# A change to a kernel

A Trainium2 kernel in raw Bass. Each change is traced through the code before it is run; then its result is given, and at the end why.

## The inputs

From the reference program:

~~~python
D_MODEL = 1024
BATCH = 1
SEQ = 256
DEPTH = 1
CHUNK = 64
Q_BLOCK = 128
SSM_WIDTH = D_MODEL // 2
SSM_GROUP = 16
SSM_GROUPS = SSM_WIDTH // SSM_GROUP
SSM_STATE = 64
ATT_HEADS = 4
ATT_SUB_DIM = 64
ATT_V_DIM = 2 * ATT_SUB_DIM
ATT_QK_WIDTH = ATT_HEADS * 2 * ATT_SUB_DIM
ATT_V_WIDTH = ATT_HEADS * ATT_V_DIM
IN_WIDTH = SSM_WIDTH + 2 * ATT_QK_WIDTH + ATT_V_WIDTH + 2 * D_MODEL
N_EXPERTS = 32
TOP_K = 4
D_EXPERT = D_MODEL
SWIGLU_ALPHA = 1.702
SWIGLU_LIMIT = 7.0
MOE_BLOCK = 256
RMS_EPS = 1e-6
kernel_name = "hybrid_s5_diffattn_moe_block"
~~~

The reference program's inputs, by name, type and shape:

~~~text
x: float32 [1, 256, 1024]
norm1_g: float32 [1, 1024]
w_in: float32 [1, 1024, 4096]
b_gate: float32 [1, 2048]
ssm_a_re: float32 [1, 32, 64]
ssm_a_im: float32 [1, 32, 64]
ssm_log_dt: float32 [1, 32]
ssm_b_re: float32 [1, 32, 64, 16]
ssm_b_im: float32 [1, 32, 64, 16]
ssm_c_re: float32 [1, 32, 16, 64]
ssm_c_im: float32 [1, 32, 16, 64]
ssm_d: float32 [1, 512]
ssm_w_glu: float32 [1, 512, 512]
ssm_b_glu: float32 [1, 512]
q_norm_g: float32 [1, 64]
k_norm_g: float32 [1, 64]
lambda_q1: float32 [1, 64]
lambda_k1: float32 [1, 64]
lambda_q2: float32 [1, 64]
lambda_k2: float32 [1, 64]
subln_g: float32 [1, 128]
w_proj_ssm: float32 [1, 512, 1024]
w_proj_att: float32 [1, 512, 1024]
w_out: float32 [1, 1024, 1024]
norm2_g: float32 [1, 1024]
w_router: float32 [1, 1024, 32]
b_router: float32 [1, 32]
w_up: float32 [1, 32, 1024, 2048]
b_up: float32 [1, 32, 2048]
w_down: float32 [1, 32, 1024, 1024]
b_down: float32 [1, 32, 1024]
~~~

## The kernel

This version passes the check below. Parts that the changes do not touch are left out, as marked.

~~~python
import math
from contextlib import ExitStack
import concourse.bass as bass
from concourse import mybir
ALU = mybir.AluOpType
ACT = mybir.ActivationFunctionType
F32 = mybir.dt.float32
I32 = mybir.dt.int32
U32 = mybir.dt.uint32
AX = mybir.AxisListType.X
P = 128
D = 1024
TOK = 256
TT = TOK // P
KT = D // P
G, PS, H = 32, 64, 16
GG = G // 2
S = G * H
L = P // H
NC = TOK // L
HEADS, SUB = 4, 64
AW = HEADS * 2 * SUB
WIN = S + 3 * AW + 2 * D
CHUNK = 64
E, TOPK = 32, 4
SLOTS = 64
EXTRA = TOK * TOPK // (SLOTS + 1)
TURN = E // 2
ALPHA, LIMIT, EPS = 1.702, 7.0, 1e-6
LAMBDA_INIT = 0.8 - 0.6 * math.exp(0.0)
BIG = 1e30
ROUND = 1.5 * 2.0 ** 23
# ... lines 33 to 35 left out
PIECE = 256
PIECES = 25
LC = 3 * E
RING = 3
SEMS = """diag scale_ps ident a_in c_in b_in vec_in d_in lam_in dve_step pool_step x_sq x_var x_rs xn xT_ps xT dt aT_in
# ... lines 41 to 47 left out
def mixer_and_experts(nc, a, out):
    ctx = ExitStack()
    with ctx:
        KB = 256
        arena = ctx.enter_context(nc.sbuf_tensor("arena", [P, 207 * KB], F32))
        u_dram = nc.dram_tensor("u_scratch", (TOK, S), F32, kind="Internal").ap()
        table_dram = nc.dram_tensor("table_scratch", (P, 3), I32, kind="Internal").ap()
        def at(kb, *dims):
            n = 1
            for d in dims:
                n *= d
            o = int(kb * KB)
            v = arena[:, o:o + n]
            names = "abcd"[:len(dims)]
            if len(dims) > 1:
                v = v.rearrange(f"p ({' '.join(names)}) -> p {' '.join(names)}",
                                **{k: d for k, d in zip(names, dims)})
            return v
        UT, DT = KT // 2, KT // 4
        SHARED = UT - 2
        ORDER = (SHARED, *range(SHARED), SHARED + 1)
        ORDER_0 = (0, 2, 1, 3)
        ORDER_LAST = (*range(SHARED, UT), *range(SHARED))
# ... lines 71 to 73 left out
        CW = 9 * H
        CR = at(0, GG, 2, CW)
        CI = at(18, GG, 2, CW)
        WR = at(36, GG, P)
        WI = at(44, GG, P)
        KK = at(36, 4, 2, P)
        WIN_M = at(52, GG, 2, P)
        MM = at(68, G, P)
        tA = at(68, GG, 9, H)
        tB = at(172, GG, 9, H)
        U = at(84, 8, 4, NC)
# ... lines 85 to 90 left out
        hx = at(96, TT, D)
# ... lines 92 to 113 left out
        mixT = at(144, KT, TOK)
# ... lines 115 to 135 left out
        small = at(205.0625, 496)
        def sm(o, *dims):
            n = 1
            for d in dims:
                n *= d
            v = small[:, o:o + n]
            names = "abc"[:len(dims)]
            if len(dims) > 1:
                v = v.rearrange(f"p ({' '.join(names)}) -> p {' '.join(names)}",
                                **{k: d for k, d in zip(names, dims)})
            return v
        g1 = sm(0, KT)
        bgate = sm(8, 16)
        bglu = sm(24, 4)
        xs = sm(28, TT)
        xs2 = sm(290 + 160, TT, 2)
        xr = sm(30, TT)
        iop = sm(32, 1)
        lamv = sm(33, 8)
        subg = sm(41, 1)
        qg = sm(42, 1)
        kg = sm(43, 1)
        dts = sm(44, 2)
        pa = sm(48, 4, GG)
        tr = sm(112, 6, GG)
        mg = sm(208, 2, GG)
        qv = sm(240, 2, TT, 8)
        smx = sm(272, 2, 2)
        nmx = sm(276, 2, 2)
        rsum = sm(280, 2, 2)
        rinv = sm(284, 2, 2)
        warm = sm(288, 1)
        hv = sm(454, TT)
        hrs = sm(456, TT)
        g2 = sm(458, KT)
        g2_rows = sm(466, KT)
        e8r, e8i = sm(290, GG), sm(306, GG)
        cfr, cfi = sm(322, GG), sm(338, GG)
        t16 = [sm(354 + 16 * i, GG) for i in range(6)]
        natA = at(158, 4, P)
        lamrow = at(198, 4, SUB)
        hT = at(152, KT, P)
        def part(tile, n):
            return tile.rearrange("p (r n j) -> p n r j", r=4, n=2)[:, n]
        bup = at(156, 512)
        bsel = at(158, SLOTS)
        bdn = at(194, 512)
        xg = at(192, KT, SLOTS)
        glu_t = at(136, 4 * P)
# ... lines 185 to 206 left out
        before = at(204.5, E)
        tabf = at(204.625, 16)
        gwT = at(148, TOK)
        h_junk = at(198, 512)
# ... lines 211 to 215 left out
        B = [ctx.enter_context(nc.psum_tensor(f"bank{i}", [P, 512], F32)) for i in range(8)]
        s = {n: ctx.enter_context(nc.semaphore(n)) for n in SEMS}
        x_in = [ctx.enter_context(nc.semaphore(f"x{t}_in")) for t in range(TT)]
        last_in = ctx.enter_context(nc.semaphore("last_piece_in"))
        slot_in = [ctx.enter_context(nc.semaphore(f"slot{i}_in")) for i in range(RING)]
        up_in = [[ctx.enter_context(nc.semaphore(f"up{i}_in")) for i in range(UT)]] * 2
        up_in[1] = up_in[0][:SHARED] + [ctx.enter_context(nc.semaphore(f"up{i}_in_odd")) for i in range(SHARED, UT)]
        dn_in = [[ctx.enter_context(nc.semaphore(f"dn{i}_in_{parity}")) for i in range(DT)]
                 for parity in ("even", "odd")]
        piece_used = ctx.enter_context(nc.semaphore("piece_used"))
        bup_in = ctx.enter_context(nc.semaphore("bup_in"))
        def slot_of(i):
            return last_piece if i == PIECES - 1 else stream[i % RING]
        def halves(i):
            return slot_of(i).rearrange("p a b -> p (a b)").rearrange("p (k n) -> p k n", k=4)
        def piece(i):
# ... lines 232 to 255 left out
        def pv(i):
            return stream[i % RING].rearrange("p a b -> p (a b)").rearrange("p (q n) -> p q n", q=4)
        w_up, w_dn, b_up = a["w_up"][0], a["w_down"][0], a["b_up"][0]
        pairs = [(gg, g2) for gg in range(GG) for g2 in range(2)]
        def probs(u, sub):
            return prob[:, u % 2, :].rearrange("p (s k) -> p s k", s=2)[:, sub, 0:P * (u % 2 + 1)]
        block = ctx.enter_context(nc.Block())
        @block.sync
        def _(sp):
            def load_up_tile(b, e, parity, j):
                sp.dma_start(up_w[parity][j],
                             w_up[bass.ds(e, 1), 2 * P * j:2 * P * (j + 1), :]
                             .rearrange("o (p r) (h n) -> p (o r) h n", r=2, h=2)).then_inc(up_in[parity][j], 16)
            def load_dn(b, e, parity, j):
                sp.dma_start(dn_w[parity][j],
                             w_dn[bass.ds(e, 1), 4 * P * j:4 * P * (j + 1), :]
                             .rearrange("o (p r) n -> p (o r) n", p=P)).then_inc(dn_in[parity][j], 16)
            for t in range(TT):
                sp.dma_start(hx[:, t, :], a["x"][0, P * t:P * t + P, :]).then_inc(x_in[t], 16)
            for dst, src in piece(0):
                sp.dma_start(dst, src).then_inc(slot_in[0], 16)
# ... lines 277 to 331 left out
                    sp.wait_ge(s["yT_ps"], 2)
                for k in ups_after.get(i, ()):
                    load_up_tile(0, 0, 0, k)
                for j in downs_after.get(i, ()):
                    load_dn(0, 0, 0, j)
            sp.wait_ge(s["mixed"], 4)
            load_up_tile(1, 1, 1, SHARED + 1)
            load_dn(1, 1, 1, 0)
            sp.wait_ge(s["out_ps"], 3)
            for q in range(4):
                sp.dma_start(bup[E * q:E * q + E], b_up[:, 512 * q:512 * q + 512]).then_inc(bup_in, 16)
            load_dn(1, 1, 1, 1)
            sp.wait_ge(s["out_ps"], 4)
            load_up_tile(1, 1, 1, SHARED)
            def load_up(b, e, parity, order=ORDER):
                for k in range(SHARED):
                    sp.wait_ge(s["up_used"], UT * b - UT + order.index(k) + 1)
                    load_up_tile(b, e, parity, k)
            def load_ahead(b, e, parity):
                sp.wait_ge(s["up_used"], UT * b - UT)
                for k in range(SHARED, UT):
                    load_up_tile(b, e, parity, k)
            def load_downs(b, e, parity):
                for j in range(DT):
                    sp.wait_ge(s["dn_used"], DT * b - 2 * DT + j + 1)
                    load_dn(b, e, parity, j)
            def expert_of(b):
                return sp.value_load(table_row[0:1, bass.ds(3 * b, 1)], min_val=0, max_val=E - 1)
            for r in range(2):
                if r == 0:
                    sp.wait_ge(s["row_used"], 1)
                else:
                    sp.wait_ge(s["up_used"], 1)
                sp.dma_start(up_w[1][0][:, r], w_up[1, 0:2 * P, :].rearrange("(p r) (h n) -> r p h n", r=2, h=2)[r])\
                    .then_inc(up_in[1][0], 16)
            for nth, j in enumerate(ORDER_0[1:]):
                sp.wait_ge(s["up_used"], nth + 2)
                if j < SHARED:
                    load_up_tile(1, 1, 1, j)
                else:
                    load_up_tile(2, 2, 0, j)
            load_downs(2, 2, 0)
# ... lines 374 to 399 left out
            for t in range(TT):
                for n in range(2):
                    sp.wait_ge(s["fin"], 2 * t + n + 1)
                    sp.dma_start(out[0, P * t:P * t + P, 512 * n:512 * n + 512],
                                 hx[:, t, 512 * n:512 * n + 512]).then_inc(s["fin_out"], 16)
            sp.wait_ge(s["fin_out"], 64)
        @block.gpsimd
        def _(pool):
            steps = [0]
            def link(ins):
                steps[0] += 1
                ins.then_inc(s["pool_step"], 1)
                pool.wait_ge(s["pool_step"], steps[0])
# ... lines 413 to 489 left out
        def _(pe):
            def piece_arrived(i):
                if i == PIECES - 1:
                    pe.wait_ge(last_in, 16)
                    return
                pe.wait_ge(slot_in[i % RING], 16 * sum(len(piece(j)) for j in range(i % RING, i + 1, RING)))
            def transposes(jobs):
                for dst, src in jobs:
                    last = pe.transpose(dst, src, ident[0:src.shape[0], 0:src.shape[0]])
                return last
# ... lines 500 to 507 left out
            def z_piece(i, tokens, bank, t):
                piece_arrived(i)
                for k in range(4):
                    last = pe.matmul(B[bank][:, :], tokens[:, 4 * (i % 2) + k, P * t:P * t + P],
                                     halves(i)[:, k, :], start=(i % 2 == 0 and k == 0),
                                     stop=(i % 2 == 1 and k == 3))
                if t == TT - 1:
                    last.then_inc(piece_used, 1)
# ... lines 516 to 536 left out
            def gate_tile(n):
                i = 8 + n // 2
                piece_arrived(i)
                if n < 2:
                    pe.wait_ge(s["u_sb"], n + 1)
                else:
                    pe.wait_ge(s["gate_sb"], n - 1)
                for k in range(KT):
                    last = pe.matmul(B[n % 2][:, 0:TOK], slot_of(i)[:, k, P * (n % 2):P * (n % 2) + P],
                                     xnT[:, k, :], start=(k == 0), stop=(k == KT - 1))
                last.then_inc(s["gate_ps"] if n % 2 == 0 else piece_used, 1)
            for n in (0, 1):
                gate_tile(n)
# ... lines 550 to 557 left out
            def turn_qk(src, after):
                for t in range(TT):
                    if after:
                        pe.wait_ge(s["qkT"], t + 1)
                    transposes([(B[2 + t][:, P * h:P * h + P], src[:, t, P * h:P * h + P])
                                for h in range(HEADS)]).then_inc(s["qkT_ps"], 1)
# ... lines 564 to 603 left out
                    def o(q):
                        return B[6 + slot // 2][32 * q:32 * q + 32, 256 * (slot % 2):256 * (slot % 2) + 256]
# ... lines 606 to 618 left out
            def turn_y():
                pe.wait_ge(s["y_sb"], 4)
                for t in range(L):
                    last = transposes([(B[6 + t // 4][:, P * (t % 4):P * (t % 4) + P],
                                        Y_sb[:, t].rearrange("p a b h -> p (a b h)"))])
                    if t % 4 == 3:
                        last.then_inc(s["yT_ps"], 1)
            units = [(h, t) for h in range(HEADS) for t in range(TT)]
            def scores(u):
                h, t = units[u]
                if u < 2:
                    pe.wait_ge(s["qkT"], 4)
                else:
                    pe.wait_ge(s["w_sb"], u - 1)
                for sub in range(2):
                    last = pe.matmul(B[2 + u % 2][:, TOK * sub:TOK * sub + P * (t + 1)],
                                     qz[:, sub, h, P * t:P * t + P], kz[:, sub, h, 0:P * (t + 1)],
                                     start=True, stop=True)
                last.then_inc(s["score"], 1)
            def turn_w(u):
                h, t = units[u]
                pe.wait_ge(s["wt"], u + 1)
                transposes([(B[2 + u % 2][:, P * j:P * j + P], wmix[:, u % 2, P * j:P * j + P])
                            for j in range(t + 1)]).then_inc(s["w_ps"], 1)
            def values(u):
                h, t = units[u]
                pe.wait_ge(s["w_sb"], u + 1)
                if u == 0:
                    pe.wait_ge(s["s_prev"], 1)
                for j in range(t + 1):
                    last = pe.matmul(B[4 + h // 2][:, TOK * (h % 2) + P * t:TOK * (h % 2) + P * t + P],
                                     v_tm[:, j, P * h:P * h + P], wTs[:, u % 2, j, :],
                                     start=(j == 0), stop=(j == t))
                last.then_inc(s["oT_ps"], 1)
            def glu():
                pe.wait_ge(s["wg"], 1)
                pe.wait_ge(s["yT"], 2)
                for q2 in range(4):
                    for q in range(4):
                        last = pe.matmul(B[q2 // 2][:, TOK * (q2 % 2):TOK * (q2 % 2) + TOK],
                                         wg[:, q, q2, :],
                                         yT[:, q, :], start=(q == 0), stop=(q == 3))
                    if q2 == 1:
                        last.then_inc(s["glu_ps"], 1)
                last.then_inc(piece_used, 1)
# ... lines 664 to 685 left out
            for n in range(KT):
# ... lines 687 to 698 left out
                if n % 4 == 3:
                    last.then_inc(piece_used, 1)
                elif n % 2 == 1:
                    last.then_inc(s["ps_ssm"], 1)
            pe.wait_ge(s["oT"], 1)
            for n in range(KT):
# ... lines 705 to 710 left out
                if n % 4 == 3:
                    last.then_inc(piece_used, 1)
                elif n % 2 == 1:
                    last.then_inc(s["ps_att"], 1)
            pe.wait_ge(s["mixed"], 4)
            def up_bias(b, banks=(0, 1)):
                pe.wait_ge(bup_in, 64)
                pe.wait_ge(s["bsel"], b + 1)
                for n in banks:
                    for h in range(2):
                        rows = slice(E * (2 * h + n), E * (2 * h + n) + E)
                        last = pe.matmul(B[n][64 * h:64 * h + 64, :], bsel[rows, :], bup[rows, :],
                                         start=True, stop=False, skip_group_check=True)
                if banks[-1] == 1:
                    last.then_inc(s["bup_used"], 1)
            def turn_h(t, half):
                pe.wait_ge(s["h"], 2 * t + half + 1)
                if t == 1:
                    pe.wait_ge(s["hT"], half + 1)
                transposes([(B[4 + half][:, P * k:P * k + P],
                             hx[:, t, P * (4 * half + k):P * (4 * half + k) + P]) for k in range(4)])\
                    .then_inc(s["hT_ps"], 1)
            def logits(t, half):
                pe.wait_ge(s["wr_g"], 1)
                pe.wait_ge(s["hT"], 2 * t + half + 1)
                for k in range(4 * half, 4 * half + 4):
                    last = pe.matmul(B[6 + t][:, 0:LC], hT[:, k, :], wr[:, k, :],
                                     start=(k == 0), stop=(k == KT - 1))
                if half == 1:
                    last.then_inc(s["lg_ps"], 1)
            def ranks(t):
                o = B[6]
                pe.wait_ge(s["routed"], t + 1)
                if t == 0:
                    pe.matmul(o[:, E:2 * E], ones, R1[:, 0:E], start=True, stop=False, skip_group_check=True)
                    pe.matmul(o[:, 0:E], ltri, R1[:, 0:E], start=False, stop=True, skip_group_check=True)\
                        .then_inc(s["rk_ps"], 1)
                else:
                    pe.matmul(o[:, E:2 * E], ltri, R1[:, E:], start=False, stop=True, skip_group_check=True)\
                        .then_inc(s["rk_ps"], 1)
            def counts():
                for u in range(TT):
                    last = pe.matmul(B[7][:, 0:E], ones, R1[:, E * u:E * u + E], start=(u == 0), stop=(u == 1),
                                     skip_group_check=True)
                last.then_inc(s["rk_ps"], 1)
            for t in range(TT):
                for i in range(21, PIECES):
                    piece_arrived(i)
                    c = i - 21
                    for k in range(4):
                        last = pe.matmul(B[2 * t + c // 2][:, :], mixT[:, 4 * (c % 2) + k, P * t:P * t + P],
                                         halves(i)[:, k, :], start=(c % 2 == 0 and k == 0),
                                         stop=(c % 2 == 1 and k == 3))
                    if c % 2 == 1:
                        last.then_inc(s["out_ps"], 1)
                    if t == 1 and c == 0:
                        turn_h(0, 0)
                        turn_h(0, 1)
                    elif t == 1 and c == 1:
                        logits(0, 0)
                        logits(0, 1)
                    elif t == 1 and c == 2:
                        turn_h(1, 0)
                        ranks(0)
            def gather_first(t):
                pe.wait_ge(s["sel"], t + 1)
                for j in range(2):
                    for n in range(2):
                        last = pe.matmul(B[2 + j][64 * n:64 * n + 64, 0:256], selg[:, t, :],
                                         hx[:, t, 512 * n + 256 * j:512 * n + 256 * j + 256],
                                         start=(t == 0), stop=(t == TT - 1), skip_group_check=True)
                    if t == TT - 1:
                        last.then_inc(s["first_rows"], 1)
            def turn_first(j):
                pe.wait_ge(s["row_right"] if j else s["row_left"], 1)
                transposes([(B[2 + j][:, P * r:P * r + P], xrow[:, P * (2 * j + r):P * (2 * j + r) + P])
                            for r in range(2)]).then_inc(s["xg_ps"], 1)
            def dense():
                pe.matmul(B[5][:, 0:256], ident, hx[:, 0, 0:256], start=True, stop=True, skip_group_check=True)
            logits(1, 0)
            turn_h(1, 1)
            gather_first(0)
            logits(1, 1)
            up_bias(0)
            dense()
            ranks(1)
            dense()
            def gather(nth):
                pe.wait_ge(s["sel"], nth + 1)
                for t in range(TT):
                    for n in range(2):
                        last = pe.matmul(B[2][64 * n:64 * n + 64, :], selg[:, t, :],
                                         hx[:, t, 512 * n:512 * n + 512], start=(t == 0), stop=(t == TT - 1),
                                         skip_group_check=True)
                last.then_inc(s["xr_ps"], 1)
            def turn_rows(nth):
                pe.wait_ge(s["xrow"], nth - 1)
                transposes([(B[2][:, P * j:P * j + P], xrow[:, P * j:P * j + P]) for j in range(4)])\
                    .then_inc(s["xg_ps"], 1)
            def scatter(last=False):
                for t in range(TT):
                    for n in range(2):
                        r = slice(64 * n, 64 * n + 64)
                        product = pe.matmul(B[4 + 2 * t + n][:, :], swT[r, t, :], y_s[r, :], start=False,
                                            stop=last, skip_group_check=True)
                        if last:
                            product.then_inc(s["summed"], 1)
            def turn_weights():
                pe.wait_ge(s["gw"], 1)
                transposes([(B[3][0:2 * E, P * t:P * t + P], gw[:, t].rearrange("p n e -> p (n e)")) for t in range(TT)]).then_inc(s["gT_ps"], 1)
            def weighted_biases():
                pe.wait_ge(s["gT"], 1)
                pe.wait_ge(s["bd_in"], 32)
                for t in range(TT):
                    for n in range(2):
                        rows = slice(E * n, E * n + E)
                        pe.matmul(B[4 + 2 * t + n][:, :], gwT[rows, P * t:P * t + P], bdn[rows, :],
                                  start=True, stop=False, skip_group_check=True)
            def expert_block(b, parity, first=False, last_block=False):
                pe.wait_ge(s["xg"], 1 if first else b + 2)
                order = ORDER_0 if first else ORDER_LAST if last_block else ORDER
                for j in order:
                    if first and j == 1:
                        pe.wait_ge(s["xg"], 2)
                    if j < SHARED:
                        pe.wait_ge(up_in[parity][j], 16 * b + (32 if j == 0 and not first else 16))
                    else:
                        pe.wait_ge(up_in[parity][j], 8 * b + (8 if parity else 16))
                    by_row = [(r, n) for r in range(2) for n in range(2)]
                    by_bank = [(r, n) for n in range(2) for r in range(2)]
# ... lines 841 to 872 left out
                for k in range(KT):
                    if k % 4 == 0:
                        pe.wait_ge(dn_in[parity][k // 4], 8 * b + (8 if parity else 16))
                    for n in range(2):
                        last = pe.matmul(B[3][64 * n:64 * n + 64, :], actT[:, k % 4, k // 4, :],
# ... lines 878 to 898 left out
        def _(act):
# ... lines 900 to 914 left out
            act.wait_ge(s["scale_ps"], 1)
            act.activation(x_scale, B[7][:, 0:TOK], ACT.Copy).then_inc(s["x_rs"], 1)
            act.wait_ge(s["trig"], 1)
            act.activation(mg[:, 0, :], pa[:, 2, :], ACT.Exp)
# ... lines 919 to 922 left out
            for t in range(TT):
                act.wait_ge(piece_used, 2)
                act.activation(u_tm[:, t, :], B[t][:, :], ACT.Copy, scale=xr[:, t:t + 1]).then_inc(s["u_sb"], 1)
            act.wait_ge(s["lam_e"], 1)
            act.activation(lamv[:, 0:2], lamv[:, 2:4], ACT.Exp).then_inc(s["lam_n"], 1)
# ... lines 928 to 933 left out
            for t in range(TT):
                act.activation(v_tm[:, t, :], B[6 + t][:, :], ACT.Copy).then_inc(s["v_sb"], 1)
            act.wait_ge(s["qk_var"], 1)
            act.activation(qv, qv, ACT.Sqrt).then_inc(s["qk_rs"], 1)
            act.wait_ge(s["vec_in"], 16 * 10)
            def gate(n):
                if n % 2 == 0:
                    act.wait_ge(s["gate_ps"], n // 2 + 1)
                else:
                    act.wait_ge(piece_used, 9 + n // 2)
                act.activation(gates[:, n, :], B[n % 2][:, 0:TOK],
                               ACT.Sigmoid, bias=bgate[:, n:n + 1]).then_inc(s["gate_sb"], 1)
            for n in range(2):
                gate(n)
            for f in range(8):
                act.wait_ge(s["wT_ps"], f + 1)
                act.activation(WIN_M[:, 2 * f:2 * f + 2].rearrange("p a b c -> p (a b c)"),
                               B[4 + f % 4][:, :], ACT.Copy).then_inc(s["wT_sb"], 1)
            act.wait_ge(s["u_back"], 64)
            act.activation(uc2.rearrange("p r s h -> p s r h"), uc.rearrange("p s (r h) -> p s r h", h=H),
                           ACT.Copy).then_inc(s["u_turn"], 1)
            for f in range(2):
                act.wait_ge(s["kk_ps"], f + 1)
                act.activation(KK[:, 2 * f:2 * f + 2].rearrange("p a b c -> p (a b c)"),
                               B[4 + f][:, :], ACT.Copy).then_inc(s["kk_sb"], 1)
            for m in range(2):
                act.wait_ge(s["U_ps"], m + 1)
                act.activation(U[:, 4 * m:4 * m + 4].rearrange("p a b c -> p (a b c)"),
                               B[6 + m][:, :], ACT.Copy).then_inc(s["U_sb"], 1)
            for m in range(2):
                act.wait_ge(s["st_ps"], m + 1)
                act.activation(S_sb[:, 2 * m:2 * m + 2].rearrange("p a b c -> p (a b c)"),
                               B[6 + m][:, :], ACT.Copy).then_inc(s["st_sb"], 1)
            for n in (2, 3, 4):
                gate(n)
            def chunk_outputs():
                for m in range(2):
                    act.wait_ge(s["y_ps"], m + 1)
                    for i in range(2):
                        act.activation(Y_sb[:, :, 2 * m + i].rearrange("p t g h -> p g t h"),
                                       B[6 + m][:, 256 * i:256 * i + 256]
                                       .rearrange("p (g t h) -> p g t h", g=2, h=H),
                                       ACT.Copy).then_inc(s["y_sb"], 1)
            def gelu_squares():
                for m in range(2):
                    act.wait_ge(s["yT_ps"], m + 1)
                    act.wait_ge(s["qkT_ps"], 4)
                    act.activation(ge1[:, 4 * m:4 * m + 4].rearrange("p a b c -> p (a b c)"),
                                   B[6 + m][:, :], ACT.Square).then_inc(s["gelu_sq"], 1)
            def softmax(u):
                t = u % 2
                act.wait_ge(s["smax"], u + 1)
                if u >= 2:
                    act.wait_ge(s["wt"], u - 1)
                for sub in range(2):
                    act.activation(probs(u, sub), B[2 + u % 2][:, TOK * sub:TOK * sub + P * (t + 1)], ACT.Exp,
                                   bias=nmx[:, u % 2, sub:sub + 1], scale=SUB ** -0.5,
                                   accum_out=rsum[:, u % 2, sub:sub + 1]).then_inc(s["prob"], 1)
            def turned(u):
                t = u % 2
                act.wait_ge(s["w_ps"], u + 1)
                if u >= 2:
                    act.wait_ge(s["oT_ps"], u - 1)
                act.activation(wTs[:, u % 2, 0:t + 1, :].rearrange("p a b -> p (a b)"),
                               B[2 + u % 2][:, 0:P * (t + 1)], ACT.Copy).then_inc(s["w_sb"], 1)
            def turned_w_glu():
                act.wait_ge(s["y_ps"], 2)
                act.wait_ge(slot_in[16 % RING], 16 * sum(len(piece(j)) for j in range(16 % RING, 17, RING)))
                for q in range(4):
                    last = act.activation(wg[:, q].rearrange("p c (t r) -> p c t r", t=4),
                                          pv(16)[:, q, :].rearrange("p (t c r) -> p c t r", t=4, c=4), ACT.Copy)
                last.then_inc(s["wg"], 1)
            def gelu_sigmoid():
                for m in range(2):
                    act.wait_ge(s["gelu_w"], m + 1)
                    act.activation(ge2[:, 4 * m:4 * m + 4].rearrange("p a b c -> p (a b c)"),
                                   ge1[:, 4 * m:4 * m + 4].rearrange("p a b c -> p (a b c)"),
                                   ACT.Sigmoid, scale=2 * math.sqrt(2 / math.pi)).then_inc(s["gelu_s"], 1)
            def squares(m):
                act.wait_ge(s["oT_ps"], 4 * m + 4)
                act.wait_ge(s["s_prev"], 1)
                act.activation(o2[:, 2 * m:2 * m + 2, :].rearrange("p a b -> p (a b)"), B[4 + m][:, :],
                               ACT.Square).then_inc(s["o_sq"], 1)
            def glu_sigmoid():
                for q in range(4):
                    if q == 0:
                        act.wait_ge(s["glu_ps"], 1)
                    if q == 2:
                        act.wait_ge(piece_used, 17)
                    act.activation(yg[:, q, :], B[q // 2][:, TOK * (q % 2):TOK * (q % 2) + TOK],
                                   ACT.Sigmoid, bias=bglu[:, q:q + 1]).then_inc(s["glu_s"], 1)
            for h in range(HEADS):
# ... lines 1026 to 1037 left out
                if h == 1:
                    chunk_outputs()
                elif h == 2:
                    gelu_squares()
            gelu_sigmoid()
# ... lines 1043 to 1045 left out
            act.activation(o_rs, o_rs, ACT.Sqrt).then_inc(s["o_rs"], 1)
            def h_square(t, half):
                act.wait_ge(s["h"], 2 * t + half + 1)
                if t + half > 0:
                    act.wait_ge(s["h_sq"], 2 * t + half)
                act.activation(h_junk, hx[:, t, 512 * half:512 * half + 512],
                               ACT.Square, accum_out=xs2[:, t, half:half + 1]).then_inc(s["h_sq"], 1)
            def h_turned(t, half):
                act.wait_ge(s["hT_ps"], 2 * t + half + 1)
                if t == 1:
                    act.wait_ge(s["lg_ps"], 1)
                act.activation(hT[:, 4 * half:4 * half + 4, :],
                               B[4 + half][:, :].rearrange("p (k n) -> p k n", k=4),
                               ACT.Copy).then_inc(s["hT"], 1)
            def h_scale(t):
                act.wait_ge(s["h_var"], t + 1)
                act.activation(hrs[:, t:t + 1], hv[:, t:t + 1], ACT.Sqrt).then_inc(s["h_rs"], 1)
            h_square(0, 0)
            h_square(0, 1)
            h_scale(0)
            h_turned(0, 0)
            h_turned(0, 1)
            h_square(1, 0)
            h_turned(1, 0)
            h_square(1, 1)
            h_turned(1, 1)
            h_scale(1)
            act.wait_ge(s["first_rows"], 1)
            act.activation(xrow.rearrange("q (j r p) -> q j r p", j=2, r=2)[:, 0],
                           B[2][:, 0:256].rearrange("q (p r) -> q r p", r=2), ACT.Copy).then_inc(s["row_left"], 1)
            act.wait_ge(s["top_e"], 1)
            for t in range(TT):
                act.activation(top_w[:, t, 0:TOPK], top_v[:, t, 0:TOPK], ACT.Exp,
                               bias=xs[:, t:t + 1], accum_out=xr[:, t:t + 1]).then_inc(s["top_x"], 1)
            def gathered_rows(nth):
                act.wait_ge(s["xr_ps"], nth - 1)
                act.activation(xrow.rearrange("q (j r p) -> q j r p", j=2, r=2),
                               B[2][:, :].rearrange("q (j p r) -> q j r p", j=2, r=2), ACT.Copy).then_inc(s["xrow"], 1)
            def expert_block(b, last_block=False):
                for n in range(2):
                    act.wait_ge(s["glu_sb"], 2 * b + n + 1)
                    act.activation(part(sig_t, n), part(glu_t, n), ACT.Sigmoid, scale=ALPHA).then_inc(s["sig"], 1)
                act.wait_ge(s["swt_ps"], b + 1)
                act.activation(swT.rearrange("p a b -> p (a b)"), B[3][:, 0:2 * P], ACT.Copy)\
                    .then_inc(s["swT"], 1)
                if not last_block:
                    gathered_rows(b + 2)
                act.wait_ge(s["aT2_ps"], b + 1)
                act.activation(actT.rearrange("p a b c -> p (a b c)"), B[3][:, :], ACT.Copy)\
                    .then_inc(s["aT2"], 1)
                act.wait_ge(s["dn_used"], DT * b + DT)
                act.activation(y_s, B[3][:, :], ACT.Copy).then_inc(s["ysb"], 1)
            act.wait_ge(s["loop_z"], 1)
            expert_block(0)
# ... lines 1100 to 1106 left out
        def _(dve):
            steps = [0]
            def link(ins):
                steps[0] += 1
                ins.then_inc(s["dve_step"], 1)
                dve.wait_ge(s["dve_step"], steps[0])
            TTo, TS, STT = dve.tensor_tensor, dve.tensor_scalar, dve.scalar_tensor_tensor
            def turned(t, half):
                dve.wait_ge(s["xT_ps"], 2 * t + half + 1)
                TTo(xT[:, 4 * half:4 * half + 4, P * t:P * t + P],
                    B[2 * t + half][:, :].rearrange("p (k n) -> p k n", k=4),
                    g1[:, 4 * half:4 * half + 4].unsqueeze(2).to_broadcast([P, 4, P]), ALU.mult)\
                    .then_inc(s["xT"], 1)
# ... lines 1120 to 1171 left out
            def per_pair(v, n):
                return v.unsqueeze(2).to_broadcast([P, GG, n])
# ... lines 1174 to 1203 left out
            def four(v, n, e):
                return v.unsqueeze(2).to_broadcast([P, GG, n, H]) if e else \
                    v.unsqueeze(3).to_broadcast([P, GG, n, H])
# ... lines 1207 to 1310 left out
            def rows_of(e):
                TS(bsel, ones[:, 0:SLOTS], e_rows[:, bass.ds(e, 1)], None, ALU.mult).then_inc(s["bsel"], 1)
            def row_max(u):
                t = u % 2
                dve.wait_ge(s["score"], u + 1)
                if u >= 2:
                    dve.wait_ge(s["prob"], 2 * (u - 1))
                link(dve.tensor_reduce(smx[:, u % 2, :], B[2 + u % 2][:, :].rearrange("p (s k) -> p s k", s=2)
                                       [:, :, 0:P * (t + 1)], AX, ALU.max))
                TS(nmx[:, u % 2, :], smx[:, u % 2, :], -SUB ** -0.5, None, ALU.mult).then_inc(s["smax"], 1)
            def difference(u):
                t = u % 2
                dve.wait_ge(s["prob"], 2 * u + 2)
                link(dve.reciprocal(rinv[:, u % 2, :], rsum[:, u % 2, :]))
                link(TTo(rinv[:, u % 2, 1:2], rinv[:, u % 2, 1:2], lamv[:, 4:5], ALU.mult))
                if u >= 2:
                    dve.wait_ge(s["w_ps"], u - 1)
                wu = wmix[:, u % 2, 0:P * (t + 1)]
                link(TS(wu, probs(u, 1), rinv[:, u % 2, 1:2], None, ALU.mult))
                STT(wu, probs(u, 0), rinv[:, u % 2, 0:1], wu, ALU.mult, ALU.add).then_inc(s["wt"], 1)
# ... lines 1331 to 1366 left out
            gf = gates.rearrange("p n t -> p (n t)")
            mf = mixT.rearrange("p n t -> p (n t)")
            for f in range(4):
                if f % 2 == 0:
                    dve.wait_ge(s["ps_ssm"], f // 2 + 1)
                else:
                    dve.wait_ge(piece_used, 18 + f // 2)
                last = TTo(mf[:, 512 * f:512 * f + 512], B[f][:, :], gf[:, 512 * f:512 * f + 512], ALU.mult)
            link(last)
            for f in range(4):
                if f % 2 == 0:
                    dve.wait_ge(s["ps_att"], f // 2 + 1)
                else:
                    dve.wait_ge(piece_used, 20 + f // 2)
                m = mtmp[:, f % 2, :]
                link(TTo(m, B[4 + f][:, :], gf[:, 2048 + 512 * f:2048 + 512 * f + 512], ALU.mult))
                TTo(mf[:, 512 * f:512 * f + 512], mf[:, 512 * f:512 * f + 512], m, ALU.add)\
                    .then_inc(s["mixed"], 1)
            dve.wait_ge(s["mixed"], 4)
            rows_of(0)
            dve.wait_ge(s["wr_in"], 64)
            TTo(wr[:, :, 0:E], wr[:, :, 0:E], g2.unsqueeze(2).to_broadcast([P, KT, E]), ALU.mult)\
                .then_inc(s["wr_g"], 1)
            def h_add(t, n):
                dve.wait_ge(s["out_ps"], 2 * t + n + 1)
                TTo(hx[:, t, 512 * n:512 * n + 512], hx[:, t, 512 * n:512 * n + 512],
                    B[2 * t + n][:, :], ALU.add).then_inc(s["h"], 1)
            def h_variance(t):
                v = hv[:, t:t + 1]
                dve.wait_ge(s["h_sq"], 2 * t + 2)
                link(TTo(v, xs2[:, t, 0:1], xs2[:, t, 1:2], ALU.add))
                link(TS(v, v, 1.0 / D, EPS, ALU.mult, ALU.add))
                dve.reciprocal(v, v).then_inc(s["h_var"], 1)
            def best_of(t):
                dve.wait_ge(s["lg_ps"], t + 1)
                dve.wait_ge(s["h_rs"], t + 1)
                link(STT(lg[:, t, :], B[6 + t][:, 0:E], hrs[:, t:t + 1], brb, ALU.mult, ALU.add))
                link(dve.max(top_v[:, t, :], lg[:, t, :]))
                link(dve.max_index(top_i[:, t, :], top_v[:, t, :], lg[:, t, :]))
                link(TTo(one_k[:, t], iota_e.unsqueeze(2).to_broadcast([P, E, TOPK]),
                         top_i[:, t, 0:TOPK].unsqueeze(1).to_broadcast([P, E, TOPK]), ALU.is_equal))
                dve.tensor_reduce(R1[:, E * t:E * t + E], one_k[:, t], AX, ALU.add).then_inc(s["routed"], 1)
            h_add(0, 0)
            h_add(0, 1)
            h_variance(0)
            h_add(1, 0)
            def ranked(t):
                dve.wait_ge(s["rk_ps"], t + 1)
                STT(rank[:, t], B[6][:, E * t:E * t + E], 1.0, R1[:, E * t:E * t + E], ALU.add, ALU.mult)\
                    .then_inc(s["rank"], 1)
                dve.wait_ge(s["rank"], t + 1)
                TS(selg[:, t, :], iota[:, 0:SLOTS], rank[:, t, 0:1], hrs[:, t:t + 1], ALU.is_equal, ALU.mult)\
                    .then_inc(s["sel"], 1)
            best_of(0)
            ranked(0)
            h_add(1, 1)
            h_variance(1)
            best_of(1)
            ranked(1)
            TS(xs, top_v[:, :, 0], -1.0, None, ALU.mult).then_inc(s["top_e"], 1)
            def one_hot(dst, e, first, weighted):
                copies = 2 if weighted else 1
                for t in range(TT):
                    last = TS(dst[:, t, :].rearrange("p (d n) -> p d n", d=copies),
                              iota[:, bass.ds(first, SLOTS)].unsqueeze(1).to_broadcast([P, copies, SLOTS]),
                              rank[:, t, bass.ds(e, 1)],
                              gw[:, t, 0, bass.ds(e, 1)] if weighted else hrs[:, t:t + 1],
                              ALU.is_equal, ALU.mult)
                return last
            def gathered(nth):
                dve.wait_ge(s["xg_ps"], nth + 1)
                TTo(xg.rearrange("p (n j) c -> p j n c", n=2),
                    B[2][:, :].rearrange("p (j n c) -> p j n c", j=4, n=2),
                    g2_rows.rearrange("p (n j) -> p j n", n=2).unsqueeze(3).to_broadcast([P, 4, 2, SLOTS]),
                    ALU.mult).then_inc(s["xg"], 1)
            def expert_block(b, this, after):
                if this is None:
                    dve.wait_ge(s["xg_ps"], 2)
                else:
                    dve.wait_ge(s["xr_ps"], b)
                if this is not None:
                    one_hot(selw, *this, True).then_inc(s["dsel"], 1)
                if after is not None:
                    one_hot(selg, *after, False).then_inc(s["sel"], 1)
                    dve.wait_ge(s["bup_used"], b + 1)
                    rows_of(after[0])
# ... lines 1453 to 1526 left out
            def entry(b):
                return [dve.value_load(table_row[0:1, bass.ds(3 * b + n, 1)], min_val=0, max_val=m)
                        for n, m in ((0, E - 1), (1, 4 * SLOTS))]
# ... lines 1530 to 1537 left out
_INS = ["x", "norm1_g", "w_in", "b_gate", "ssm_a_re", "ssm_a_im", "ssm_log_dt", "ssm_b_re", "ssm_b_im",
# ... lines 1539 to 1541 left out
def kernel(**inputs):
# ... lines 1543 to 1547 left out
    for name in _INS:
        v = np.ascontiguousarray(inputs[name])
        arrays[f"in_{name}"] = v
        aps[name] = nc.dram_tensor(f"in_{name}", v.shape, mybir.dt.from_np(v.dtype), kind="ExternalInput").ap()
    out = nc.dram_tensor("out_y", (1, TOK, D), F32, kind="ExternalOutput").ap()
# ... lines 1553 to 1556 left out
~~~

## The check

Each version is built for the chip and then run in the instruction-level simulator with its race detector on. The run must end, and the outputs must be finite and agree with the reference within bounds. A version can fail by a data race, a semaphore race, a deadlock, NaN or inf, wrong values, a read of memory that it has not written, or a refusal by the build. The simulator fills memory that was never written with NaN and refuses most reads of bytes that still belong to an earlier tile. The race detector takes semaphore waits and drains, with what follows from them, as order. Queue order serves between TensorE's matmuls and transposes, except in the row-tile case below; on another engine it does not order a compute instruction's write after an earlier compute instruction's read, whatever the distance. It also counts as data races, when nothing orders them, two engines on one PSUM bank and 32-partition quadrant, reads included; two matmuls from different row tiles of one tiling mode into one bank and quadrant; and two Pool instructions in which different Q7 cores both read or both write the same 16 partitions, the cores being counted from each operand's start partition. A wait on an engine's compute instruction covers its earlier compute instructions. Most reads of SBUF or PSUM bytes last written under another tensor's name are refused, padding included.

## Change 1, to the kernel above

~~~diff
--- before.py
+++ after.py
@@ -169,6 +169,7 @@
         hrs = sm(456, TT)
         g2 = sm(458, KT)
         g2_rows = sm(466, KT)
+        xs_right = sm(474, 1)
         e8r, e8i = sm(290, GG), sm(306, GG)
         cfr, cfi = sm(322, GG), sm(338, GG)
         t16 = [sm(354 + 16 * i, GG) for i in range(6)]
@@ -341,7 +342,7 @@
             for q in range(4):
                 sp.dma_start(bup[E * q:E * q + E], b_up[:, 512 * q:512 * q + 512]).then_inc(bup_in, 16)
             load_dn(1, 1, 1, 1)
-            sp.wait_ge(s["out_ps"], 4)
+            sp.wait_ge(s["out_ps"], 5)
             load_up_tile(1, 1, 1, SHARED)
             def load_up(b, e, parity, order=ORDER):
                 for k in range(SHARED):
@@ -730,10 +731,18 @@
                 transposes([(B[4 + half][:, P * k:P * k + P],
                              hx[:, t, P * (4 * half + k):P * (4 * half + k) + P]) for k in range(4)])\
                     .then_inc(s["hT_ps"], 1)
+            def turn_last(quarter):
+                pe.wait_ge(s["h"], 4 + quarter)
+                pe.wait_ge(s["hT"], 2)
+                transposes([(B[1 if quarter else 5][:, P * k:P * k + P],
+                             hx[:, 1, P * (4 + 2 * quarter + k):P * (4 + 2 * quarter + k) + P]) for k in range(2)])\
+                    .then_inc(s["hT_ps"], 1)
             def logits(t, half):
                 pe.wait_ge(s["wr_g"], 1)
                 pe.wait_ge(s["hT"], 2 * t + half + 1)
                 for k in range(4 * half, 4 * half + 4):
+                    if t == 1 and k == 6:
+                        pe.wait_ge(s["hT"], 5)
                     last = pe.matmul(B[6 + t][:, 0:LC], hT[:, k, :], wr[:, k, :],
                                      start=(k == 0), stop=(k == KT - 1))
                 if half == 1:
@@ -757,6 +766,22 @@
                 for i in range(21, PIECES):
                     piece_arrived(i)
                     c = i - 21
+                    if t == 1 and c >= 2:
+                        for half in range(2):
+                            for k in range(4):
+                                if c == 3 and half == 1 and k == 2:
+                                    turn_last(0)
+                                last = pe.matmul(B[0 if half else 3][:, 0:256], mixT[:, 4 * (c - 2) + k, P:2 * P],
+                                                 halves(i)[:, k, 256 * half:256 * half + 256],
+                                                 start=(c == 2 and k == 0), stop=(c == 3 and k == 3))
+                            if c == 3:
+                                last.then_inc(s["out_ps"], 1)
+                                if half == 0:
+                                    logits(1, 0)
+                        if c == 2:
+                            turn_h(1, 0)
+                            ranks(0)
+                        continue
                     for k in range(4):
                         last = pe.matmul(B[2 * t + c // 2][:, :], mixT[:, 4 * (c % 2) + k, P * t:P * t + P],
                                          halves(i)[:, k, :], start=(c % 2 == 0 and k == 0),
@@ -769,12 +794,9 @@
                     elif t == 1 and c == 1:
                         logits(0, 0)
                         logits(0, 1)
-                    elif t == 1 and c == 2:
-                        turn_h(1, 0)
-                        ranks(0)
-            def gather_first(t):
+            def gather_first(t, columns=range(2)):
                 pe.wait_ge(s["sel"], t + 1)
-                for j in range(2):
+                for j in columns:
                     for n in range(2):
                         last = pe.matmul(B[2 + j][64 * n:64 * n + 64, 0:256], selg[:, t, :],
                                          hx[:, t, 512 * n + 256 * j:512 * n + 256 * j + 256],
@@ -787,12 +809,11 @@
                             for r in range(2)]).then_inc(s["xg_ps"], 1)
             def dense():
                 pe.matmul(B[5][:, 0:256], ident, hx[:, 0, 0:256], start=True, stop=True, skip_group_check=True)
-            logits(1, 0)
-            turn_h(1, 1)
-            gather_first(0)
+            gather_first(0, (0,))
+            turn_last(1)
             logits(1, 1)
+            gather_first(0, (1,))
             up_bias(0)
-            dense()
             ranks(1)
             dense()
             def gather(nth):
@@ -1067,8 +1088,15 @@
             h_turned(0, 1)
             h_square(1, 0)
             h_turned(1, 0)
-            h_square(1, 1)
-            h_turned(1, 1)
+            for quarter, total in enumerate((xs2[:, 1, 1:2], xs_right)):
+                act.wait_ge(s["h"], 4 + quarter)
+                act.wait_ge(s["h_sq"], 3 + quarter)
+                act.activation(h_junk[:, 0:256], hx[:, 1, 512 + 256 * quarter:768 + 256 * quarter],
+                               ACT.Square, accum_out=total).then_inc(s["h_sq"], 1)
+                act.wait_ge(s["hT_ps"], 4 + quarter)
+                act.activation(hT[:, 4 + 2 * quarter:6 + 2 * quarter, :],
+                               B[1 if quarter else 5][:, 0:256].rearrange("p (k n) -> p k n", k=2),
+                               ACT.Copy).then_inc(s["hT"], 1)
             h_scale(1)
             act.wait_ge(s["first_rows"], 1)
             act.activation(xrow.rearrange("q (j r p) -> q j r p", j=2, r=2)[:, 0],
@@ -1391,10 +1419,18 @@
                 dve.wait_ge(s["out_ps"], 2 * t + n + 1)
                 TTo(hx[:, t, 512 * n:512 * n + 512], hx[:, t, 512 * n:512 * n + 512],
                     B[2 * t + n][:, :], ALU.add).then_inc(s["h"], 1)
+            def h_add_quarter(quarter):
+                c = 256 * quarter
+                dve.wait_ge(s["out_ps"], 4 + quarter)
+                TTo(hx[:, 1, 512 + c:768 + c], hx[:, 1, 512 + c:768 + c], B[0 if quarter else 3][:, 0:256], ALU.add)\
+                    .then_inc(s["h"], 1)
             def h_variance(t):
                 v = hv[:, t:t + 1]
                 dve.wait_ge(s["h_sq"], 2 * t + 2)
                 link(TTo(v, xs2[:, t, 0:1], xs2[:, t, 1:2], ALU.add))
+                if t == 1:
+                    dve.wait_ge(s["h_sq"], 5)
+                    link(TTo(v, v, xs_right, ALU.add))
                 link(TS(v, v, 1.0 / D, EPS, ALU.mult, ALU.add))
                 dve.reciprocal(v, v).then_inc(s["h_var"], 1)
             def best_of(t):
@@ -1419,7 +1455,8 @@
                     .then_inc(s["sel"], 1)
             best_of(0)
             ranked(0)
-            h_add(1, 1)
+            h_add_quarter(0)
+            h_add_quarter(1)
             h_variance(1)
             best_of(1)
             ranked(1)
~~~

### Trace

1. The hunks in order.
- `xs_right = sm(474, 1)`: one new float in `small`.
- SP: wait `out_ps` 4 becomes 5 before `load_up_tile(1, 1, 1, SHARED)`.
- PE `turn_last(quarter)`: two transposes of `hx[:,1]` into B5 or B1; waits `h`, `hT`; increments `hT_ps`.
- PE `logits`: extra wait `hT` 5 at t=1, k=6.
- PE output loop: t=1, c=2,3 split into 256-column halves in B3 and B0; `logits(1,0)` and `turn_last(0)` move inside.
- `gather_first` takes `columns`; the tail is reordered; `turn_h(1,1)` and one `dense()` go.
- ACT: `h_square(1,1)` and `h_turned(1,1)` become a two-quarter loop over B5, B1.
- DVE: `h_add_quarter` reads B3, B0; `h_variance(1)` adds `xs_right`.

2. `xs_right`. `g2_rows` spans 466..473, so 474 is free of printed names and below 496. ACT writes it by `accum_out` at quarter 1 (`h_sq` 5). DVE reads it after `wait_ge(h_sq, 5)`. Written before read.

3. Counts. `out_ps`: t=0 gives 1, 2; t=1 c=1 gives 3; c=3 half 0 gives 4, half 1 gives 5. `h`: 1, 2, 3, then quarters 4, 5. `hT_ps`: `turn_h` 1, 2, 3, `turn_last` 4, 5. `hT` and `h_sq` follow the same pattern to 5. Each has one incrementing engine. SP's wait for 5 lands on the last matmul reading `mixT` and piece 24, as 4 did before. Any later waits on these semaphores in left-out lines are not guessed at.

4. Values of the split product. Before, B3 held pieces 23 and 24 with `mixT` k-tiles `4*(c%2)+k`. Now `4*(c-2)+k` gives 0..3 at c=2 and 4..7 at c=3, the same tiles. Half 0 takes piece columns 0:256 into B3 and is added to `hx[:,1,512:768]`; half 1 takes 256:512 into B0, added to 768:1024. Each bank gets `start` at c=2, k=0. Does any start land in B0 or B3 mid-group? Between them run `turn_h(1,0)` (B4), `ranks(0)` (B6), `logits(1,0)` (B7), `turn_last(0)` (B5). None. The PSUM page of the Trainium skill states that a start clears bits in its own bank only, so both sums survive.

5. B0 reuse at c=2. DVE last read B0 in `h_add(0,0)` (`h` 1). PE passed `wait h>=1` and `h>=2` in `turn_h(0,·)` at c=0. Ordered. The new DVE read of B0 waits `out_ps` 5. `up_bias(0)` then writes B0 after `turn_last(1)` waited `h` 5, which is that read's own increment.

6. B3. DVE quarter 0 reads after `out_ps` 4. The next PE write is `gather_first(0,(1,))`, after `turn_last(0)` waited `h` 4. While DVE reads B3, PE writes B7 and B0 only, which are different banks.

7. B5. `h_turned(0,1)` read it (`hT` 2); `turn_last` waits `hT` 2. ACT reads `B[5][:,0:256]` after `hT_ps` 4 and increments `hT` to 4. The remaining `dense()` writes B5 after `logits(1,1)` waited `hT` 4 and 5. Closed by those waits.

8. B1. DVE read it in `h_add(0,1)` (`h` 2), covered long before `turn_last(1)`. ACT reads it after `hT_ps` 5, giving `hT` 5. `up_bias(0)` writes B1 with `start=True` after the k=6 wait `hT` 5. The transposes in B1 precede that start in PE order, so the bias group is not disturbed.

9. `hT` write after read. The removed `h_turned(1,1)` carried `wait lg_ps 1`, protecting `hT[:,4:8]` from overwriting what `logits(0,1)` reads. The new loop lacks it, but `h_turned(1,0)` runs earlier on ACT and executes the same wait. A passed wait orders all later ACT instructions, so the protection remains. Reads: k=4,5 need `hT` 4, which `2*1+1+1` gives; k=6,7 need 5, waited at k=6. Source tiles: quarter 0 transposes `hx` tiles 4,5 into `hT[:,4:6]`; quarter 1 tiles 6,7 into `hT[:,6:8]`. They match.

10. `h_junk` and squares. Quarter 0 waits `h_sq` 3 (`h_square(1,0)`), quarter 1 waits 4, so successive writes to `h_junk` are chained. Columns read are 512:768 and 768:1024 after `h` 4 and 5. The variance is `xs2[1,0] + xs2[1,1] + xs_right`; first add waits `h_sq` 4, second waits 5, and `link` orders the chain on `v`.

11. `logits(1,0)` earlier. It writes B7 after `hT` 3. No printed reader of B7 comes before `best_of(1)` (`lg_ps` 2). The group in B7 spans k=0..7; in between PE touches B0, B5, B2, B1 only. Its earlier B7 reader (`B[4+f]`, f=3) is covered by `mixed` 4.

12. `gather_first(0,(0,))` writes B2 after `sel` 1. DVE's `h_add(1,0)` read B2 before `ranked(0)`, and PE also passed `h` 4 in `turn_last(0)`. At t=0 nothing increments `first_rows`. Both j still get their `start`, in B2 and B3; no printed PE write hits B2 or B3 afterwards before the t=1 call, which is among the omitted lines. The default `range(2)` keeps that call's meaning. Row tiles: `up_bias` (32 rows) into B0 and B1 follows full-row matmuls as before, with waits `h` 5 and `hT` 5 in between that imply those earlier PE writes completed.

13. Is there a cycle? DVE order: `h_add(1,0)`, `best_of(0)`, `ranked(0)`, quarter 0, quarter 1, `h_variance(1)`. PE at c=2: `turn_h(1,0)` needs `h` 3 (from `out_ps` 3) and `hT` 1; `ranks(0)` needs `routed` 1 (`lg_ps` 1, `h_rs` 1), all available. c=3 half 0 gives `out_ps` 4. `logits(1,0)` needs `hT` 3: ACT `h_square(1,0)` needs `h` 3, `h_turned(1,0)` needs `hT_ps` 3. Met. `turn_last(0)` needs `h` 4: DVE needs `rk_ps` 1 and `out_ps` 4, both issued earlier. Then `out_ps` 5, `h` 5, `turn_last(1)`, `hT_ps` 5. ACT quarter 0 needs `h` 4, `hT_ps` 4; quarter 1 needs 5 and 5. `up_bias` needs `bup_in` 64, issued by SP after `out_ps` 3. `ranks(1)` needs `lg_ps` 2 and `h_rs` 2, which follows `h_sq` 5. Every wait has a producer that does not depend on it.

14. Two engines on a bank. ACT reads B5, B1 while DVE reads B0, B3, B6; B4 is read by ACT after `hT_ps` 3 alone. DVE reads B6 in `ranked(0)` while PE writes elsewhere until `ranks(1)` waits `routed` 2; PE had also passed `sel` 1. Operands are legal: fp32, one PSUM input per DVE instruction, 256 columns per matmul. A transpose inside an open group of another bank already occurs with `turn_h(1,0)` at c=2, and it touches no bits of B0.

15. Weighing. No race, cycle or wrong index follows from the printed lines. The riskiest new accesses are `up_bias(0)` writing B0 and B1 after the new readers, closed by `pe.wait_ge(s["h"], 4 + quarter)` and `pe.wait_ge(s["hT"], 5)`, and the ACT write to `hT[:,4:8]`, closed by the `lg_ps` wait in `h_turned(1,0)`. The residual risk lies in omitted lines using these semaphores. The version should pass.

Verdict before the run: it passes the check (chance of passing: 85 in 100).

### Result

The version passed the check. It also gave the right result on a Trainium2 chip.

## Why change 1 passed

A near version failed with a data race:

~~~text
PsumBankConflict: PSUM bank conflict (core 0): DVE READ(bank3) and the earlier PE WRITE(bank3) both use PSUM bank 3, partitions 0-31, and nothing orders them: the earlier instruction is PE instruction #603 and engine DVE is only synchronized with PE instructions through #597.
Prior Instruction I-1501 :  PE Matmult out=[dt.float32@bank3_set+256:[[512, 128], [1, 256]]] in=[dt.float32@arena_set+29440:[[52992, 128], [1, 256]], dt.float32@arena_set+38272:[[52992, 128], [1, 128]]] start_tensor_calc=False stop_tensor_calc=False tile_size=(128, 128) tile_position=(0, 0) 
[cut]
~~~

From that version to this one (the hunks that bear on the fault; one other is left out):

~~~diff
--- before.py
+++ after.py
@@ -767,20 +767,24 @@
                     piece_arrived(i)
                     c = i - 21
-                    if t == 1 and c == 3:
+                    if t == 1 and c >= 2:
                         for half in range(2):
                             for k in range(4):
-                                if half == 1 and k == 2:
+                                if c == 3 and half == 1 and k == 2:
                                     turn_last(0)
-                                last = pe.matmul(B[3][:, 256 * half:256 * half + 256], mixT[:, 4 + k, P:2 * P],
+                                last = pe.matmul(B[0 if half else 3][:, 0:256], mixT[:, 4 * (c - 2) + k, P:2 * P],
                                                  halves(i)[:, k, 256 * half:256 * half + 256],
-                                                 start=False, stop=(k == 3), skip_group_check=True)
-                            last.then_inc(s["out_ps"], 1)
-                            if half == 0:
-                                logits(1, 0)
+                                                 start=(c == 2 and k == 0), stop=(c == 3 and k == 3))
+                            if c == 3:
+                                last.then_inc(s["out_ps"], 1)
+                                if half == 0:
+                                    logits(1, 0)
+                        if c == 2:
+                            turn_h(1, 0)
+                            ranks(0)
                         continue
                     for k in range(4):
                         last = pe.matmul(B[2 * t + c // 2][:, :], mixT[:, 4 * (c % 2) + k, P * t:P * t + P],
                                          halves(i)[:, k, :], start=(c % 2 == 0 and k == 0),
-                                         stop=(c % 2 == 1 and k == 3), skip_group_check=True)
+                                         stop=(c % 2 == 1 and k == 3))
                     if c % 2 == 1:
                         last.then_inc(s["out_ps"], 1)
@@ -1422,5 +1423,5 @@
                 c = 256 * quarter
                 dve.wait_ge(s["out_ps"], 4 + quarter)
-                TTo(hx[:, 1, 512 + c:768 + c], hx[:, 1, 512 + c:768 + c], B[3][:, c:c + 256], ALU.add)\
+                TTo(hx[:, 1, 512 + c:768 + c], hx[:, 1, 512 + c:768 + c], B[0 if quarter else 3][:, 0:256], ALU.add)\
                     .then_inc(s["h"], 1)
             def h_variance(t):
~~~

The change lets VectorE add the first quarter of the last product while TensorE still computes the second. At c=3, `out_ps` 4 covers only the half-0 matmuls, so the read in `h_add_quarter(0)` is unordered against the half-1 matmuls at k=0 and k=1; those at k=2 and k=3 follow the wait for `h` 4 in `turn_last(0)`. `B[0 if half else 3][:, 0:256]` keeps this safe: half 1 lands in B0, and `B[0 if quarter else 3]` reads B0 only after `out_ps` 5.

The near version kept both halves in `B[3][:, 256 * half:256 * half + 256]`. Its message names a PE write at `bank3_set+256`, 256 columns wide, which is a half-1 matmul. The DVE read of bank 3 is quarter 0, since quarter 1 waits `out_ps` 5. The count agrees: after #597, the matmul that gives `out_ps` 4, come the four matmuls of `logits(1, 0)` and then half 1 at k=0 and k=1, which ends at #603.

The deciding rule is in the message and in the Trainium skill, "PSUM — Partial Sum Buffer": two engines on one bank and quadrant collide even at disjoint columns, with an error status and mostly wrong reads. The near version on a chip: not run.

Moving half 1 to B0 forces the split back to c=2, so that each bank gets its own `start`. B0 is free by then through the `h` waits in `turn_h(0, ·)`, and `up_bias(0)` rewrites it only after `turn_last(1)` has waited `h` 5.

The trace in hindsight. The forecast was right. Step 6 decided it: B3 is read after `out_ps` 4 while TensorE works in other banks, and steps 5, 7 and 8 closed the reuse of B0, B5 and B1. The statement in step 6, "PE writes B7 and B0 only", holds: `turn_h(1, 0)` and `ranks(0)` precede `out_ps` 4, and `turn_last(0)` waits `h` 4 before it writes B5. Steps 11 and 12 rested on left-out lines: other users of B7, and the t=1 call of `gather_first`. The pass and the right result on a chip settle those doubts for this run.

To carry over. When a matmul result is split so that one part is read out of PSUM while TensorE still writes the other, check that the parts lie in different banks or quadrants; disjoint columns of one bank do not suffice. Then check that the newly borrowed bank has its own `start` and waits covering its previous reader and next writer.
